# A change to a kernel

A Trainium2 kernel in raw Bass. Each change is traced through the code before it is run; then its result is given, and at the end why.

## The inputs

From the reference program:

~~~python
D_MODEL = 1024
BATCH = 1
SEQ = 256
DEPTH = 2
N_EVEN = (DEPTH + 1) // 2
N_ODD = DEPTH // 2
D_FF = 2816
NORM_EPS = 1e-6
ATTN_HEADS = 8
HEAD_DIM = 64
ATTN_WIDTH = ATTN_HEADS * HEAD_DIM
ROT_DIM = HEAD_DIM // 4
ROPE_THETA = 500000.0
MOBA_BLOCK = 256
MOBA_TOPK = 3
MOBA_Q_CHUNK = 32
LRU_WIDTH = 512
LRU_HEADS = 8
LRU_HEAD_DIM = LRU_WIDTH // LRU_HEADS
LRU_CONV = 4
LRU_C = 8.0
AB_IN = 3 * ATTN_WIDTH + 2 * LRU_WIDTH
AB_OUT = ATTN_WIDTH + LRU_WIDTH
SC_WIDTH = D_MODEL
SC_CONV = 3
DEPTH_2 = 1
GRID_W = 64
CTX_LEN = 256
MIX_WIDTH = D_MODEL
FOURIER_HEAD_DIM = 64
FOURIER_WIDTH = MIX_WIDTH // 4
FOURIER_HEADS = FOURIER_WIDTH // FOURIER_HEAD_DIM
SSD_WIDTH = MIX_WIDTH - FOURIER_WIDTH
SSD_HEAD_DIM = 64
SSD_HEADS = SSD_WIDTH // SSD_HEAD_DIM
SSD_GROUPS = 4
SSD_STATE = 128
GROUP_STATE = SSD_GROUPS * SSD_STATE
CONV_WIDTH = 3
CHUNK = 128
N_MOD = 9
MACARON_WEIGHT = 0.5
EPS = 1e-6
CONV_DIM = GROUP_STATE + SSD_WIDTH + GROUP_STATE
_drawn_inputs = setup_inputs
def setup_inputs(seed=0):
    out = dict(first_inputs(seed))
    for name, value in second_inputs(seed + 1).items():
        if name != "x":
            out[name + "_2"] = value
    return out
def setup_inputs(seed=0):
    import zlib
    import numpy as np
    out = dict(_drawn_inputs(seed))
    spreads = {}
    factors = {'lru_gate_a_b': 27.893,
     'lru_gate_x_b': 8.0,
     'ctx_2': 35.912,
     'ada_b_2': 3.429,
     'ffn1_norm_pre_2': 2.83,
     'ffn1_norm_post_2': 3.506,
     'conv_b_2': 8.0,
     'd_skip_2': 30.123,
     'ffn2_norm_pre_2': 3.141,
     'ffn2_norm_post_2': 3.976,
     'c_ctx_2': 4.283}
    for name, (base, spread) in spreads.items():
        noise = np.random.default_rng([zlib.crc32(name.encode()), seed]).standard_normal(out[name].shape)
        drawn = base * np.exp(spread * noise) if base else spread * noise
        out[name] = jnp.asarray(drawn.astype(out[name].dtype))
    for name, factor in factors.items():
        out[name] = (out[name] * factor).astype(out[name].dtype)
    return out
~~~

## The kernel

This version passes the check below. Parts that the changes do not touch are left out, as marked.

~~~python
from contextlib import ExitStack
import numpy as np
import concourse.bass as bass
from concourse import mybir
F32 = mybir.dt.float32
F32R = mybir.dt.float32r
ACT = mybir.ActivationFunctionType
ALU = mybir.AluOpType
AX = mybir.AxisListType
P = 128
D = 1024
KT = D // P
# ... lines 13 to 19 stand in the diff
HEADS, HD = 8, 64
HALF_ROT = HD // 8
LRU_W = 512
LT = LRU_W // P
LRU_CONV = 4
LRU_C = 8.0
SC_CONV = 3
# ... lines 27 to 29 left out
GW = SSD_W // SSD_G
HPG = SSD_H // SSD_G
FOURIER = 256
XBC_T = (512 + SSD_W + 512) // P
CM_T, XS_T, BM_T = 0, 4, 10
NDT = 2 * SSD_H
N_MOD = 9
EPS = 1e-6
# ... lines 38 to 46 stand in the diff
for _name, _n in PHASES:
    BASE[_name] = NSLOT
    NSLOT += _n
SUB = [name for name, _ in PHASES]
FFNS = [s for s, name in enumerate(SUB) if "ffn" in name]
# ... lines 52 to 57 left out
EARLY = [s for s in range(1, len(SUB)) if SOURCE[s] != s - 1]
READY = [s for s in EARLY if s in FFNS and s - 1 in FFNS]
LEFT = {s: 2 if s in WITH_POST else 0 for s in range(len(SUB))}
NORMS = [("pre", 0, t) for t in range(TT)]
for _s in range(len(SUB)):
# ... lines 63 to 67 left out
for _s in range(len(SUB)):
# ... lines 69 to 72 left out
X_NEW_N = {s: 2 * TT * (i + 1) for i, s in enumerate(WITH_POST)}
FIRST_N = {}
# ... lines 75 to 85 stand in the diff
        def sem(name):
            return stack.enter_context(nc.semaphore(name))
        raw = sb("raw", [P, RING, SLOT])
        w_hi = sb("w_hi", [P, RING, SLOT], F32R)
        w_lo = sb("w_lo", [P, RING, SLOT], F32R)
        hT_hi = sb("hT_hi", [P, KT, TOK], F32R)
        hT_lo = sb("hT_lo", [P, KT, TOK], F32R)
        actT_hi = sb("actT_hi", [P, 2, TOK], F32R)
        actT_lo = sb("actT_lo", [P, 2, TOK], F32R)
# ... lines 95 to 99 left out
        shift_row = sb("shift_row", [P, D])
        post_row = sb("post_row", [P, D])
        mod_row = sb("mod_row", [P, D])
# ... lines 103 to 107 left out
        arena = sb("arena", [P, 13580])
        ident = sb("ident", [P, P])
        lru_cols = sb("lru_cols", [P, LT, 8])
        rope = sb("rope", [P, TT, 2, HALF_ROT])
        sc_cols = sb("sc_cols", [P, KT, SC_CONV])
        ssd_cols = sb("ssd_cols", [P, XBC_T, 4])
        ssd_rows = sb("ssd_rows", [P, 2 * NDT + SSD_H])
        ssd_norm = sb("ssd_norm", [P, SSD_W])
        tri = sb("tri", [P, 2, TT, TOK])
# ... lines 117 to 125 stand in the diff
        neg_a = sb("neg_a", [P, NDT])
# ... lines 127 to 131 left out
        gu = stack.enter_context(nc.psum_tensor("gu", [P, TT, 512], F32))
        tp = stack.enter_context(nc.psum_tensor("tp", [P, TT, 512], F32))
        def part(at, *shape):
            n = int(np.prod(shape))
            v = arena[:, at:at + n]
            if len(shape) == 2:
                v = v.rearrange("p (a b) -> p a b", a=shape[0])
# ... lines 139 to 148 stand in the diff
        gelu = part(2060, LT, TOK)
# ... lines 150 to 161 left out
        causal = mod_row[:, 0:3 * P]
        lru_tmp = mod_row[:, 384:416].rearrange("p (q i) -> p q i", q=8)
        soft = mod_row[:, 416:480].rearrange("p (q h t) -> p q h t", q=4, h=HEADS)
        gate_bd = shift_row[:].rearrange("p (g i c) -> p g i c", g=2, i=LT)
# ... lines 166 to 184 left out
        landed = [sem(f"landed_{r}") for r in range(RING)]
        hi_ready, lo_ready, slot_used = sem("hi_ready"), sem("lo_ready"), sem("slot_used")
        consts, late_consts, c_loaded, ctx_loaded, x_loaded, stored = sem("consts"), sem("late_consts"), sem("c_loaded"), sem("ctx_loaded"), sem("x_loaded"), sem("stored")
        row_pre, row_post, pre_mod, post_mod = sem("row_pre"), sem("row_post"), sem("pre_mod"), sem("post_mod")
        halves = sem("halves")
        ssq_ready, rstd_ready, x_new, xn_ready = sem("ssq_ready"), sem("rstd_ready"), sem("x_new"), sem("xn_ready")
        hT_psum, hT_hi_ready, hT_lo_ready = sem("hT_psum"), sem("hT_hi_ready"), sem("hT_lo_ready")
        first_tok = sem("first_tok")
# ... lines 193 to 200 stand in the diff
        lru_tanh, lru_decay, lru_ratio, lru_root, rec_ready = sem("lru_tanh"), sem("lru_decay"), sem("lru_ratio"), sem("lru_root"), sem("rec_ready")
        roped, qkT_psum, qkT_hi, qkT_lo = sem("roped"), sem("qkT_psum"), sem("qkT_hi"), sem("qkT_lo")
        scores_done, masked_ready, exp_ready = sem("scores_done"), sem("masked_ready"), sem("exp_ready")
        expT_psum, expT_ready, attn_psum, attn_ready = sem("expT_psum"), sem("expT_ready"), sem("attn_psum"), sem("attn_ready")
        sc_gate, sc_mixed = sem("sc_gate"), sem("sc_mixed")
        dt_z, dt_exp, dta_ready, a_exp = sem("dt_z"), sem("dt_exp"), sem("dta_ready"), sem("a_exp")
        p_psum, p_ready, p_arg, p_exp = sem("p_psum"), sem("p_ready"), sem("p_arg"), sem("p_exp")
        pads, xbc_evac, conv_done, xbc_ready = sem("pads"), sem("xbc_evac"), sem("conv_done"), sem("xbc_ready")
        tokT_psum, tok_ready, xdt_ready = sem("tokT_psum"), sem("tok_ready"), sem("xdt_ready")
        state_psum, state_ready, wide_ready = sem("state_psum"), sem("state_ready"), sem("wide_ready")
        four_psum, four_ready = sem("four_psum"), sem("four_ready")
        yoff_psum, yoff_used, cb_psum, cb_ready = sem("yoff_psum"), sem("yoff_used"), sem("cb_psum"), sem("cb_ready")
# ... lines 213 to 219 stand in the diff
            return ctx_x if s in CTX else x
        def dn_bank(b):
# ... lines 222 to 231 stand in the diff
            return gu[:, half, :] if t and SUB[s] in APART else tp[:, half, :]
        def half_of(half):
            return slice(half * D // 2, (half + 1) * D // 2)
        x_cols = dn[:, :, :].rearrange("p t d -> p (t d)")
# ... lines 236 to 252 stand in the diff
            sp.wait_ge(stored, 16 * TT)
        def slot_landed(eng, n, it=0):
            eng.wait_ge(landed[n % RING], 16 * (n // RING + 1) + 16 * it)
        @block.tensor
        def _(pe):
            def transposed(s, t):
                if t and SUB[s] not in APART:
                    pe.wait_ge(hT_lo_ready, 2 * (TT * s + t))
                for half in range(2):
                    pe.wait_ge(xn_ready, 2 * (TT * s + t) + half + 1)
                    for q in range(4):
                        k = 4 * half + q
                        m = pe.transpose(in_bank(s, t, half)[:, q * P:(q + 1) * P], xn[:, t, k * P:(k + 1) * P], ident[:])
                    m.then_inc(hT_psum, 1)
# ... lines 267 to 291 left out
            def down_slot(n, a_hi, a_lo, k, tiles, start, stop, it=0, used=True):
                pe.wait_ge(lo_ready, n + 1 + RING * it)
                r = n % RING
                for t in tiles:
                    for half in range(2):
                        c = slice(512 * half, 512 * (half + 1))
                        for q, (a, w) in enumerate(((a_hi, w_hi), (a_lo, w_hi), (a_hi, w_lo))):
                            m = pe.matmul(dn[:, t, c], a[:, k, t * P:(t + 1) * P], w[:, r, c],
                                          start=start and q == 0, stop=stop and q == 2)
                        if stop and (half == 0 or not used):
                            m.then_inc(first_tok, 1)
                if used:
                    m.then_inc(slot_used, 1)
            def out_proj(n, order, parts, first=True):
# ... lines 306 to 308 left out
                for t in range(TT):
# ... lines 310 to 327 stand in the diff
            def first_slots(s, n0, between=None):
# ... lines 329 to 343 left out
            def ffn(s, n0):
                c0 = FFNS.index(s) * STEPS
                end = LAST[s] - 2
                def act_transposed(c, it=0, bank=tp[:, 0, :]):
                    pe.wait_ge(act_ready, TT * (c + 1) + TT * it)
                    for t in range(TT):
                        for kk in range(2):
                            m = pe.transpose(bank[:, kk * TOK + t * P:kk * TOK + (t + 1) * P],
                                             act_tok[:, t, kk * P:(kk + 1) * P], ident[:])
                    m.then_inc(actT_psum, 1)
                def gate_up(n, r=0):
                    for si in range(4):
                        wide_slot(n + si, si, range(TT), gu, it=r)
                def down(n, c, first=False, r=0, it=0):
# ... lines 358 to 415 stand in the diff
                down_slot(end + 1, a_hi, a_lo, 1, [0], False, True, used=False)
# ... lines 417 to 420 left out
            def ab(s, n0):
# ... lines 422 to 578 left out
            def ssd(s, n0):
# ... lines 580 to 662 left out
                out_proj(n0 + 25, range(2, KT), [MIX0["ssd"] + MIX_SSD] * KT, first=False)
# ... lines 664 to 671 stand in the diff
        def _(act):
            def copy(o, i, done, **kw):
                act.activation(o, i, ACT.Copy, **kw).then_inc(done, 1)
# ... lines 675 to 681 left out
            def after_slots(n, count, it=0):
                for q in range(count):
                    upper(n + q + RING, it)
# ... lines 685 to 695 left out
            def in_squares(s, tiles=range(TT)):
                for t in tiles:
                    for half in range(2):
                        if SOURCE[s] is not None:
                            act.wait_ge(x_new, X_NEW_N[SOURCE[s]] - 2 * TT + 2 * t + half + 1)
                        else:
                            act.wait_ge(ctx_loaded if s in CTX else x_loaded, 16)
                        c = half_of(half)
                        act.activation(xn[:, t, c], stream_of(s)[:, t, c], ACT.Square, scale=1.0 / D ** 0.5,
                                       accum_out=ssq[:, t, half:half + 1]).then_inc(ssq_ready, 1)
            def in_upper(s, tiles=range(TT)):
                for t in tiles:
                    for half in range(2):
# ... lines 709 to 719 stand in the diff
                    act.wait_ge(actT_psum, c + 1 + it)
                    copy(o[:, 0:2, :], bank.rearrange("p (k c) -> p k c", k=2), actT_hi_ready)
                def gate(t):
                    act.activation(silu[:, t, :], gu[:, t, 0:FS], ACT.Silu).then_inc(silu_ready, 1)
                def gates(n, r=0):
                    act.wait_ge(slot_used, n + 4 + RING * r)
                    gate(0)
                    gate(1)
                def step(j, it=0):
# ... lines 729 to 739 left out
                    elif j == STEPS - 1:
                        after_slots(n + 3, 2)
                        act_upper(c0 + STEPS - 1, o=last_act(s)[0])
# ... lines 743 to 765 stand in the diff
                else:
# ... lines 767 to 769 left out
                    act.wait_ge(slot_used, n0 + 4)
                    gate(1)
                after_slots(n0 + 3, 1)
# ... lines 773 to 793 stand in the diff
                    for i in range(LT):
                        act.activation(o[:, i, :], dn[:, g, i * TOK:(i + 1) * TOK], ACT.Sigmoid,
                                       bias=lru_cols[:, i, 5 + g:6 + g]).then_inc(gates_ready, 1)
# ... lines 797 to 802 left out
            def ab(s, n0):
                act.wait_ge(late_consts, ALL_LATE)
                act.wait_ge(lam_z, 1)
                act.activation(lru_tmp[:, 1, :], lru_tmp[:, 1, :], ACT.Exp).then_inc(lam_exp, 1)
                after_slots(n0, 4)
# ... lines 808 to 814 stand in the diff
                    copy(lx[:, 2 * pair:2 * pair + 2, LRU_CONV - 1:],
                         dn[:, 0, pair * 512:(pair + 1) * 512].rearrange("p (i c) -> p i c", i=2), ab_evac)
                for pair in range(2):
                    after_slots(n0 + 8 + 2 * pair, 2)
                    act.wait_ge(slot_used, n0 + 8 + 2 * pair + 2)
# ... lines 820 to 924 left out
            def ssd(s, n0):
# ... lines 926 to 969 left out
                for t in range(TT):
# ... lines 971 to 974 left out
# ... lines 975 to 984 stand in the diff
# ... lines 985 to 1003 left out
        def _(dve):
            steps = [0]
            def then(ins):
                steps[0] += 1
                ins.then_inc(dve_step, 1)
                dve.wait_ge(dve_step, steps[0])
# ... lines 1010 to 1016 left out
            def after_slots(n, count, it=0):
                for q in range(count):
                    rest(n + q + RING, it)
# ... lines 1020 to 1048 left out
            def normalised(s, tiles=range(TT)):
                for t in tiles:
                    dve.wait_ge(rstd_ready, NORM_N["pre", s, t])
                    if s in MOD:
                        dve.wait_ge(pre_mod, PRE_MOD_N[s])
                    else:
                        dve.wait_ge(row_pre, PRE_DMA_N[s])
                    for half in range(2):
                        c = half_of(half)
                        m = dve.scalar_tensor_tensor(xn[:, t, c], stream_of(s)[:, t, c], rstd[:, t:t + 1], pre_row[:, c],
                                                     ALU.mult, ALU.mult)
                        if s in MOD:
                            then(m)
                            m = dve.tensor_tensor(xn[:, t, c], xn[:, t, c], shift_row[:, c], ALU.add)
                        m.then_inc(xn_ready, 1)
# ... lines 1064 to 1069 left out
            def log1p(tiles):
# ... lines 1071 to 1075 left out
                then(dve.tensor_scalar(acc, s2, 1.0 / 17, None, ALU.mult))
# ... lines 1077 to 1095 stand in the diff
                    dve.wait_ge(actT_hi_ready, c + 1 + it)
                    lower(o[1][:, 0:2, :], bank.rearrange("p (k c) -> p k c", k=2), o[0][:, 0:2, :], actT_lo_ready)
# ... lines 1098 to 1100 left out
                def gates(c, it=0):
                    gated(c, 0, it)
# ... lines 1103 to 1111 stand in the diff
                        act_lower(c0 + STEPS - 1, bank=gu[:, 0, :])
                        in_lower(s + 1, [1])
                    elif j == STEPS - 1:
                        after_slots(n + 3, 2)
                        act_lower(c0 + STEPS - 1, o=last_act(s))
# ... lines 1117 to 1139 stand in the diff
                    after_slots(n0 + 2, 2)
# ... lines 1141 to 1145 left out
                if s == TAIL:
                    dve.wait_ge(p_exp, 1)
                    then(dve.tensor_tensor(exp_p[:, :, :], exp_p[:, :, :], dt[:, :, :], ALU.mult))
# ... lines 1149 to 1169 stand in the diff
                then(dve.tensor_scalar(lru_tmp[:, 0, :], lam, -1.0, None, ALU.mult))
# ... lines 1171 to 1174 left out
                then(dve.scalar_tensor_tensor(lru_tmp[:, 5, :], lru_tmp[:, 4, :], 2.0, lru_tmp[:, 5, :], ALU.mult, ALU.add))
# ... lines 1176 to 1182 stand in the diff
                for j in range(LRU_CONV):
# ... lines 1184 to 1333 left out
            def ssd(s, n0):
# ... lines 1335 to 1397 left out
                for t in range(TT):
# ... lines 1399 to 1401 left out
                    dve.wait_ge(mix_hi, MIX0["ssd"] + 3 + 2 * t)
# ... lines 1403 to 1411 stand in the diff
            rest(2)
# ... lines 1413 to 1431 left out
        def _(pool):
            steps = [0]
            def then(ins):
                steps[0] += 1
                ins.then_inc(pool_step, 1)
                pool.wait_ge(pool_step, steps[0])
            def inverse_root(kind, s, t):
                eps = EPS / 0.25 if kind == "post" and s in FFNS else EPS
                c = slice(t + (2 if kind == "post" else 0), t + (2 if kind == "post" else 0) + 1)
                pool.wait_ge(ssq_ready, 2 * NORM_N[kind, s, t] - 1)
                pool.tensor_scalar(ms[:, c], ssq[:, c, 0], eps, None, ALU.add).then_inc(pool_step, 1)
                pool.wait_ge(ssq_ready, 2 * NORM_N[kind, s, t])
                steps[0] += 1
                pool.wait_ge(pool_step, steps[0])
# ... lines 1446 to 1458 stand in the diff
                    pool.wait_ge(pre_mod, PRE_MOD_N[s])
            def rows_out(s):
# ... lines 1461 to 1481 stand in the diff
            for s, name in enumerate(SUB):
                if s in EARLY and s - 1 in WITH_POST:
                    pool.wait_ge(x_new, X_NEW_N[s - 1])
                if s in WITH_POST:
# ... lines 1486 to 1506 stand in the diff
                    for t in range(TT):
# ... lines 1508 to 1511 left out
                if s in WITH_POST:
                    for t in range(TT):
# ... lines 1514 to 1522 stand in the diff
    return w.reshape(KT, P, -1, P).transpose(2, 1, 0, 3).reshape(-1, SLOT)
# ... lines 1524 to 1527 left out
def swiglu_slots(w_gate, w_up, w_down):
    slots = []
    for j in range(STEPS):
        c = slice(j * FS, (j + 1) * FS)
        slots.append(wide(np.concatenate([w_gate[:, c], w_up[:, c]], axis=1)))
        if j:
            slots.append(w_down[(j - 1) * FS:j * FS])
    slots.append(w_down[(STEPS - 1) * FS:])
    return slots
def mixed_columns(w, which):
    return np.concatenate([columns(w[:, c:c + P]) for c in which])
def kernel(x, ffn1_w_gate, ffn1_w_up, ffn1_w_down, ffn2_w_gate, ffn2_w_up, ffn2_w_down, norm_pre,
# ... lines 1540 to 1544 left out
           ffn2_w_gate_2, ffn2_w_up_2, ffn2_w_down_2):
# ... lines 1546 to 1561 stand in the diff
        "ctx_ffn": first,
# ... lines 1563 to 1571 left out
    stream = np.concatenate([w for name, _ in PHASES for w in phases[name]])
# ... lines 1573 to 1579 left out
    pre, post = (np.stack([norms[name][q] for name in SUB]) for q in range(2))
# ... lines 1581 to 1586 left out
    def tiles(v):
        return np.moveaxis(v.reshape(*v.shape[:-1], -1, P), (-1, -2), (0, 1))
    lru_cols = np.concatenate([tiles(lru_conv_w[0])] + [tiles(v.reshape(1, LRU_W)) for v in
                              (lru_conv_b[0], lru_gate_a_b[0], lru_gate_x_b[0], lru_lambda[0])], axis=2)
# ... lines 1591 to 1596 left out
    by_tile = lambda m: m.reshape(TT, P, TOK).transpose(1, 0, 2)
    small_arrays = {
# ... lines 1599 to 1603 left out
        "sc_cols": tiles(c_conv_w[0]),
        "ssd_cols": np.concatenate([tiles(conv_w_2[0]), tiles(conv_b_2)], axis=2),
        "tri": np.stack([by_tile(pos[:, None] <= pos[None, :]), by_tile(pos[:, None] >= pos[None, :])], axis=1),
# ... lines 1607 to 1627 stand in the diff
    return results.results[0]["out"].reshape(1, TOK, D)
~~~

## The check

Each version is built for the chip and then run in the instruction-level simulator with its race detector on. The run must end, and the outputs must be finite and agree with the reference within bounds. A version can fail by a data race, a semaphore race, a deadlock, NaN or inf, wrong values, a read of memory that it has not written, or a refusal by the build. The simulator fills memory that was never written with NaN and refuses most reads of bytes that still belong to an earlier tile. The race detector takes semaphore waits and drains, with what follows from them, as order. Queue order serves between TensorE's matmuls and transposes, except in the row-tile case below; on another engine it does not order a compute instruction's write after an earlier compute instruction's read, whatever the distance. It also counts as data races, when nothing orders them, two engines on one PSUM bank and 32-partition quadrant, reads included; two matmuls from different row tiles of one tiling mode into one bank and quadrant; and two Pool instructions in which different Q7 cores both read or both write the same 16 partitions, the cores being counted from each operand's start partition. A wait on an engine's compute instruction covers its earlier compute instructions. Most reads of SBUF or PSUM bytes last written under another tensor's name are refused, padding included.

## Change 1, to the kernel above

~~~diff
--- before.py
+++ after.py
@@ -13,7 +13,6 @@
 TOK = 256
 TT = TOK // P
 WARM = 18
-LOW = 32
 FF = 2816
 FS = 256
 STEPS = FF // FS
@@ -38,9 +37,11 @@
 SLOT = 1024
 RING = 6
 SLOTS_FFN = 6 * STEPS
-ADA_CH = N_MOD * D // 512
-ADA_FIRST = 3
-PHASES = [("ffn_0", SLOTS_FFN + 4 * ADA_CH), ("ab", 28), ("ffn_1", SLOTS_FFN),
+ADA_N = N_MOD * D // P
+ADA_Q = D // P
+ADA_RING = 2
+ADA_GROUP = ADA_N // 3
+PHASES = [("ffn_0", SLOTS_FFN), ("ab", 28), ("ffn_1", SLOTS_FFN),
           ("ctx_ffn", SLOTS_FFN), ("ffn_2", SLOTS_FFN), ("sc", 32), ("ctx_mix", 11), ("ffn_3", SLOTS_FFN),
           ("ffn_4", SLOTS_FFN), ("ssd", 31), ("ffn_5", SLOTS_FFN)]
 BASE, NSLOT = {}, 0
@@ -75,11 +76,17 @@
 for _s in range(len(SUB)):
     for _k in (["gu"] if _s in FFNS and _s not in READY else []) + (["dn"] if _s in WITH_POST else []):
         FIRST_N[_k, _s] = max(FIRST_N.values(), default=0) + (1 if _k == "gu" else 3)
+ADA_IN = {}
+for _s in FFNS[:4]:
+    for _j in range(2 if _s == 0 else 1, STEPS):
+        _done = sum(len(v) for v in ADA_IN.values())
+        ADA_IN[_s, _j] = list(range(_done, min(_done + 2, ADA_N)))
+ADA_TURN = {(FFNS[1], 6): 0, (FFNS[2], 8): 1, (FFNS[3], 9): 2}
 LAST = [BASE[name] + dict(PHASES)[name] for name in SUB]
 APART = ("sc", "ctx_mix")
 MIX_AB, MIX_SC, MIX_SSD = 3, 2, 5
 MIX0 = {"ab": 0, "sc": MIX_AB, "ssd": MIX_AB + MIX_SC}
-def build(nc, weights, x_in, ctx_in, pre_rows, post_rows, small, mod, out):
+def build(nc, weights, ada_w, x_in, ctx_in, pre_rows, post_rows, small, mod, out):
     with ExitStack() as stack:
         def sb(name, shape, dt=F32):
             return stack.enter_context(nc.sbuf_tensor(name, shape, dt))
@@ -117,9 +124,8 @@
         dft_l = sb("dft_l", [P, 2, TT, TOK])
         dft_d = sb("dft_d", [P, 2, P])
         fourier_bd = sb("fourier_bd", [P, 2, P])
-        c_cols = sb("c_cols", [P, 2, KT])
-        silu_c = sb("silu_c", [P, 2, KT])
-        c_split = sb("c_split", [P, KT, 64], F32R)
+        mod_cols = sb("mod_cols", [P, ADA_N, 2])
+        ada_bias = sb("ada_bias", [2 * ADA_GROUP, 3, P])
         dt_tmp = sb("dt_tmp", [P, 6, TT * NDT])
         dt = sb("dt", [P, TT, NDT])
         dta = sb("dta", [P, TT, NDT])
@@ -139,10 +145,10 @@
             elif len(shape) == 3:
                 v = v.rearrange("p (a b c) -> p a b c", a=shape[0], b=shape[1])
             return v
-        mod_bias = arena[0:2, 0:N_MOD * D]
-        mod_sum = arena[0:2, N_MOD * D:N_MOD * D + 1536]
-        mod_out = arena[0:2, N_MOD * D + 1536:N_MOD * D + 3072]
-        mod_low = mod_row[0:2, 480:992]
+        ada_raw = part(0, ADA_RING, D)
+        ada_out = part(2 * D, 2, D)
+        c_row = part(8204, 2, D)
+        mod_t = dt_tmp[0:2 * ADA_GROUP, :, :].rearrange("p a b -> p (a b)")[:, 0:P]
         ctx_x = arena[:, 11532:11532 + TT * D].rearrange("p (t d) -> p t d", t=TT)
         lx = part(0, LT, TOK + LRU_CONV - 1)
         xc = part(1036, LT, TOK)
@@ -193,8 +199,9 @@
         silu_ready, act_ready = sem("silu_ready"), sem("act_ready")
         actT_psum, actT_hi_ready, actT_lo_ready = sem("actT_psum"), sem("actT_hi_ready"), sem("actT_lo_ready")
         dve_step, pool_step = sem("dve_step"), sem("pool_step")
-        c_ready, c_split_ready = sem("c_ready"), sem("c_split_ready")
-        ada_low, ada_out, ada_biased, ada_stored = sem("ada_low"), sem("ada_out"), sem("ada_biased"), sem("ada_stored")
+        c_ready = sem("c_ready")
+        ada_landed = [sem(f"ada_landed_{q}") for q in range(ADA_RING)]
+        ada_used, mod_turned, mod_biased, ada_stored = sem("ada_used"), sem("mod_turned"), sem("mod_biased"), sem("ada_stored")
         mixT_psum, mix_hi, mix_lo = sem("mixT_psum"), sem("mix_hi"), sem("mix_lo")
         ab_evac, xc_ready, gates_done, gates_ready = sem("ab_evac"), sem("xc_ready"), sem("gates_done"), sem("gates_ready")
         lam_z, lam_exp, lru_c_ready = sem("lam_z"), sem("lam_exp"), sem("lru_c_ready")
@@ -213,7 +220,7 @@
         rows_psum, arg_ready, dec_ready, g_ready = sem("rows_psum"), sem("arg_ready"), sem("dec_ready"), sem("g_ready")
         row_split_hi, row_split, y_taken, y_gated = sem("row_split_hi"), sem("row_split"), sem("y_taken"), sem("y_gated")
         y_psum, gsq_ready, gr_ready, y_ready = sem("y_psum"), sem("gsq_ready"), sem("gr_ready"), sem("y_ready")
-        late_tiles = {"ada_b": mod_bias, "lru_cols": lru_cols, "rope": rope, "causal": causal, "sc_cols": sc_cols, "ssd_cols": ssd_cols,
+        late_tiles = {"ada_b": ada_bias, "lru_cols": lru_cols, "rope": rope, "causal": causal, "sc_cols": sc_cols, "ssd_cols": ssd_cols,
                       "tri": tri, "dft_l": dft_l, "dft_d": dft_d, "fourier_bd": fourier_bd, "gate_bd": gate_bd}
         ALL_LATE = 16 * (len(late_tiles) + 2)
         def stream_of(s):
@@ -222,10 +229,8 @@
             return dn[:, b // 2, (b % 2) * 512:(b % 2) * 512 + 512]
         def any_bank(b):
             return dn_bank(b) if b < 4 else gu[:, b - 4, :] if b < 6 else tp[:, b - 6, :]
-        def ada_bank(m):
-            return dn_bank(m) if m < ADA_FIRST else tp[:, 1, :]
         def last_act(s):
-            return (actT_hi, actT_lo) if s == 0 or s + 1 in READY else (hT_hi, hT_lo)
+            return (actT_hi, actT_lo) if s + 1 in READY else (hT_hi, hT_lo)
         def xbc_bank(turn, p):
             return dn_bank(p % 4) if turn else any_bank([4, 5, 0, 1, 2][p])
         def in_bank(s, t, half):
@@ -236,17 +241,29 @@
         block = stack.enter_context(nc.Block())
         @block.sync
         def _(sp):
-            def load(n_first, r, it):
-                n = n_first + r
+            def load(n):
+                if n >= NSLOT:
+                    return
                 if n >= RING:
-                    sp.wait_ge(lo_ready, n - RING + 1 + RING * it)
-                sp.dma_start(raw[:, r, :], weights[bass.ts(n + RING * it, P), :]).then_inc(landed[r], 16)
+                    sp.wait_ge(lo_ready, n - RING + 1)
+                sp.dma_start(raw[:, n % RING, :], weights[bass.ts(n, P), :]).then_inc(landed[n % RING], 16)
+            def ada_load(i):
+                if i == len(sum([ADA_IN[k] for k in ADA_IN if k[0] == 0], [])):
+                    sp.wait_ge(rec_ready, 1)
+                if i >= ADA_RING:
+                    sp.wait_ge(ada_used, i - ADA_RING + 1)
+                sp.dma_start(ada_raw[:, i % ADA_RING, :], ada_w[bass.ts(i, P), :]).then_inc(ada_landed[i % ADA_RING], 16)
             sp.dma_start(x[:], x_in.rearrange("(t p) d -> p t d", p=P)).then_inc(x_loaded, 16)
-            for r in range(RING):
-                load(0, r, 0)
-            with sp.Fori(0, NSLOT // RING - 1) as it:
-                for r in range(RING):
-                    load(RING, r, it)
+            for n in range(RING):
+                load(n)
+            for s, name in enumerate(SUB):
+                for n in range(BASE[name], LAST[s]):
+                    load(n + RING)
+                    at = n - BASE[name] - 4
+                    if s in FFNS and at % 6 in (1, 4):
+                        slots = ADA_IN.get((s, at // 6 + 1), [])
+                        if at % 6 // 3 < len(slots):
+                            ada_load(slots[at % 6 // 3])
             for t in range(TT):
                 sp.wait_ge(x_new, X_NEW_N[len(SUB) - 1] - 2 * TT + 2 * t + 2)
                 sp.dma_start(out[t * P:(t + 1) * P, :], x[:, t, :]).then_inc(stored, 16)
@@ -310,18 +327,6 @@
                     for i, k in enumerate(order[-2:]):
                         pe.wait_ge(mix_lo, parts[k])
                         down_slot(n + len(order) - 2 + i, hT_hi, hT_lo, k, [t], False, i == 1, used=t == 1)
-            def ada_chunk(n, m, it=0, r=0):
-                if m >= ADA_FIRST:
-                    pe.wait_ge(ada_out, m + ADA_FIRST * it)
-                for si in range(4):
-                    pe.wait_ge(lo_ready, n + si + 1 + RING * r)
-                    for kk in range(2):
-                        k = 2 * si + kk
-                        for q, w in enumerate((w_hi, w_lo)):
-                            mm = pe.matmul(ada_bank(m)[0:64, :], c_split[:, k, :],
-                                           w[:, (n + si) % RING, kk * 512:(kk + 1) * 512],
-                                           start=k == 0 and q == 0, stop=k == KT - 1 and q == 1)
-                    mm.then_inc(slot_used, 1)
             def keep_warm(count, o=tp[:, 1, :]):
                 for _ in range(count):
                     pe.matmul(o, hT_hi[:, 2, 0:P], hT_hi[:, 2:4, :].rearrange("p k c -> p (k c)")[:, 0:o.shape[1]], start=True, stop=True)
@@ -358,58 +363,44 @@
                     pe.wait_ge(actT_lo_ready, c + 1 + it)
                     for kk in range(2):
                         down_slot(n + kk, actT_hi, actT_lo, kk, range(TT), first and kk == 0, False, it=r)
+                def mod_transposed(group):
+                    pe.wait_ge(ada_used, ADA_GROUP * (group + 1))
+                    cols = mod_cols[:, ADA_GROUP * group:ADA_GROUP * (group + 1), :].rearrange("p i v -> p (i v)")
+                    pe.transpose(tp[0:2 * ADA_GROUP, 1, 0:P], cols, ident[:]).then_inc(mod_turned, 1)
                 def step(j, it=0):
                     n = n0 + 4 + 6 * (j - 1)
                     act_transposed(c0 + j - 1, it)
                     gate_up(n, it)
+                    if (s, j) in ADA_TURN:
+                        mod_transposed(ADA_TURN[s, j])
                     if j == 1:
                         if s == TAIL:
                             context_states()
                         if s in EARLY:
                             pe.wait_ge(x_new, X_NEW_N[max(WITH_POST[:WITH_POST.index(s)])])
                     down(n + 4, c0 + j - 1, j == 1, it, it)
-                def steps_with_ada(n, j, m, first=False, it=0):
-                    r, i2 = 4 * it, 2 * it
-                    gate_up(n, r)
-                    ada_chunk(n + 4, m, it, r)
-                    down(n + 8, c0 + j - 1, first, r, i2)
-                    act_transposed(c0 + j, i2)
-                    gate_up(n + 10, r)
-                    ada_chunk(n + 14, m + 1, it, r)
-                    down(n + 18, c0 + j, False, r, i2)
-                    act_transposed(c0 + j + 1, i2)
-                    ada_chunk(n + 20, m + 2, it, r)
                 if s in READY:
                     gate_up(n0)
                 else:
                     first_slots(s, n0, context_x_tokens if s == TAIL else None)
                     if s == TAIL:
                         context_b_tokens()
-                if s == 0:
-                    pe.wait_ge(c_split_ready, 1)
-                    for m in range(ADA_FIRST):
-                        if m == ADA_FIRST - 1:
-                            act_transposed(c0)
-                        ada_chunk(n0 + 4 + 4 * m, m)
-                    steps_with_ada(n0 + 16, 1, ADA_FIRST, first=True)
-                    with pe.Fori(0, STEPS // 2 - 1) as it:
-                        steps_with_ada(n0 + 40, 3, 2 * ADA_FIRST, it=it)
+                for j in range(1, STEPS - 1):
+                    step(j)
+                act_transposed(c0 + STEPS - 2)
+                gate_up(end - 6)
+                pe.wait_ge(actT_lo_ready, c0 + STEPS - 1)
+                if any(k[0] == s for k in ADA_TURN):
+                    pe.wait_ge(mod_biased, 1 + max(g for k, g in ADA_TURN.items() if k[0] == s))
+                if s + 1 in READY:
+                    transposed(s + 1, 0)
+                    down(end - 2, c0 + STEPS - 2)
+                    act_transposed(c0 + STEPS - 1, bank=gu[:, 0, :])
+                    transposed(s + 1, 1)
                 else:
-                    step(1)
-                    with pe.Fori(0, STEPS - 3) as it:
-                        step(2, it)
-                    act_transposed(c0 + STEPS - 2)
-                    gate_up(end - 6)
-                    pe.wait_ge(actT_lo_ready, c0 + STEPS - 1)
-                    if s + 1 in READY:
-                        transposed(s + 1, 0)
-                        down(end - 2, c0 + STEPS - 2)
-                        act_transposed(c0 + STEPS - 1, bank=gu[:, 0, :])
-                        transposed(s + 1, 1)
-                    else:
-                        down_slot(end - 2, actT_hi, actT_lo, 0, range(TT), False, False)
-                        act_transposed(c0 + STEPS - 1)
-                        down_slot(end - 1, actT_hi, actT_lo, 1, range(TT), False, False)
+                    down_slot(end - 2, actT_hi, actT_lo, 0, range(TT), False, False)
+                    act_transposed(c0 + STEPS - 1)
+                    down_slot(end - 1, actT_hi, actT_lo, 1, range(TT), False, False)
                 pe.wait_ge(actT_lo_ready, c0 + STEPS)
                 a_hi, a_lo = last_act(s)
                 down_slot(end, a_hi, a_lo, 0, [0], False, False, used=False)
@@ -664,8 +655,6 @@
             pe.wait_ge(consts, 16)
             for s, name in enumerate(SUB):
                 if s and s not in EARLY:
-                    if s == 1:
-                        pe.wait_ge(ada_out, ADA_CH)
                     keep_warm(WARM)
                 {"ctx_mix": ctx_mix, "ab": ab, "sc": sc, "ssd": ssd}.get(name, ffn)(s, BASE[name])
         @block.scalar
@@ -709,11 +698,6 @@
                         act.wait_ge(hT_psum, 2 * (TT * s + t) + half + 1)
                         copy(hT_hi[:, 4 * half:4 * half + 4, t * P:(t + 1) * P],
                              in_bank(s, t, half).rearrange("p (k c) -> p k c", k=4), hT_hi_ready)
-            def ada_lower(n, m, r=0):
-                act.wait_ge(slot_used, n + RING * r)
-                if 0 < m < ADA_FIRST:
-                    act.wait_ge(ada_out, m)
-                copy(mod_low, ada_bank(m)[LOW:LOW + 2, :], ada_low)
             def ffn(s, n0):
                 c0 = FFNS.index(s) * STEPS
                 def act_upper(c, it=0, o=actT_hi, bank=tp[:, 0, :]):
@@ -743,23 +727,6 @@
                         after_slots(n + 5, 1)
                     else:
                         after_slots(n + 3, 3, it)
-                def steps_with_ada(n, j, it=0):
-                    r, i2 = 4 * it, 2 * it
-                    after_slots(n, 3, r)
-                    gates(n, r)
-                    after_slots(n + 3, 4, r)
-                    ada_lower(n + 8, ADA_FIRST, r)
-                    after_slots(n + 7, 3, r)
-                    act_upper(c0 + j, i2)
-                    after_slots(n + 10, 3, r)
-                    gates(n + 10, r)
-                    after_slots(n + 13, 4, r)
-                    ada_lower(n + 18, ADA_FIRST, r)
-                    after_slots(n + 17, 3, r)
-                    act_upper(c0 + j + 1, i2)
-                    after_slots(n + 20, 3, r)
-                    ada_lower(n + 24, ADA_FIRST, r)
-                    after_slots(n + 23, 1, r)
                 if s in READY:
                     after_slots(n0, 3)
                     gates(n0)
@@ -773,21 +740,13 @@
                 if s == TAIL:
                     context_b_tokens()
                 if s == 0:
-                    for m in range(ADA_FIRST):
-                        if m == ADA_FIRST - 1:
-                            act_upper(c0)
-                        after_slots(n0 + 4 + 4 * m, 4)
-                        ada_lower(n0 + 8 + 4 * m, m)
-                    steps_with_ada(n0 + 16, 1)
-                    with act.Fori(0, STEPS // 2 - 1) as it:
-                        steps_with_ada(n0 + 40, 3, it)
-                else:
-                    step(1)
-                    with act.Fori(0, STEPS - 3) as it:
-                        step(2, it)
-                    if s + 1 in READY:
-                        in_squares(s + 1)
-                    step(STEPS - 1)
+                    act.wait_ge(c_loaded, 32)
+                    act.activation(c_row[:, :, :], c_row[:, :, :], ACT.Silu).then_inc(c_ready, 1)
+                for j in range(1, STEPS - 1):
+                    step(j)
+                if s + 1 in READY:
+                    in_squares(s + 1)
+                step(STEPS - 1)
             def lru_gates():
                 for g, o in enumerate((rgate, igate)):
                     act.wait_ge(gates_done, g + 1)
@@ -808,7 +767,7 @@
                 act.wait_ge(slot_used, n0 + 4)
                 for t in range(TT):
                     copy(qk[:, t, 0:HEADS, :], gu[:, t, :].rearrange("p (h d) -> p h d", h=HEADS), ab_evac, scale=HD ** -0.5)
-                act.wait_ge(ada_stored, 16 * (ADA_CH // ADA_FIRST))
+                act.wait_ge(ada_used, len(sum([ADA_IN[k] for k in ADA_IN if k[0] == 0], [])))
                 for pair in range(2):
                     after_slots(n0 + 4 + 2 * pair, 2)
                     act.wait_ge(slot_used, n0 + 4 + 2 * pair + 2)
@@ -975,10 +934,7 @@
                     copy(hT_hi[:, 6:8, c], gu[:, t, 0:TOK].rearrange("p (k c) -> p k c", k=2), mix_hi)
                 after_slots(n0 + 23, 6)
             act.dma_start(ident[:], small["ident"]).then_inc(consts, 16)
-            act.dma_start(c_cols[:], small["c_cols"]).then_inc(c_loaded, 16)
             in_squares(0)
-            act.wait_ge(c_loaded, 16)
-            act.activation(silu_c[:], c_cols[:], ACT.Silu).then_inc(c_ready, 1)
             upper(0)
             in_upper(0, [0])
             upper(1)
@@ -1077,19 +1033,20 @@
                 for k in range(15, 2, -2):
                     then(dve.scalar_tensor_tensor(acc, acc, 1.0 / k, s2, ALU.add, ALU.mult))
                 then(dve.scalar_tensor_tensor(acc, acc, 1.0, s1, ALU.add, ALU.mult))
-            def split_c():
-                dve.wait_ge(c_ready, 1)
-                dve.wait_ge(halves, 2)
-                for v in range(2):
-                    then(dve.tensor_copy(c_split[:, :, v], silu_c[:, v, :]))
-                    m = dve.tensor_tensor(c_split[:, :, LOW + v], silu_c[:, v, :], c_split[:, :, v].bitcast(F32), ALU.subtract)
-                m.then_inc(c_split_ready, 1)
-            def ada_sum(m, group, it=0):
-                dve.wait_ge(ada_low, m + 1 + ADA_FIRST * it)
+            def ada_sums(i):
+                dve.wait_ge(ada_landed[i % ADA_RING], 16 * (i // ADA_RING + 1))
+                if i:
+                    dve.wait_ge(ada_used, i)
+                w = ada_raw[:, i % ADA_RING, :]
+                rows = (0, 1) if i < 5 * ADA_Q else (0,)
+                for v in rows:
+                    m = dve.tensor_tensor_reduce(ada_out[:, v, :], w, c_row[:, v, :], 1.0, 0.0, ALU.mult, ALU.add, mod_cols[:, i, v:v + 1])
+                m.then_inc(ada_used, 1)
+            def mod_rows(group):
+                dve.wait_ge(mod_turned, group + 1)
                 if group:
-                    dve.wait_ge(ada_biased, group + it)
-                at = m % ADA_FIRST * 512
-                dve.tensor_tensor(mod_sum[:, at:at + 512], ada_bank(m)[0:2, :], mod_low, ALU.add).then_inc(ada_out, 1)
+                    dve.wait_ge(ada_stored, 16 * group)
+                dve.tensor_tensor(mod_t, tp[0:2 * ADA_GROUP, 1, 0:P], ada_bias[:, group, :], ALU.add).then_inc(mod_biased, 1)
             def ffn(s, n0):
                 c0 = FFNS.index(s) * STEPS
                 def act_lower(c, it=0, o=(actT_hi, actT_lo), bank=tp[:, 0, :]):
@@ -1103,9 +1060,16 @@
                     gated(c, 1, it)
                 def step(j, it=0):
                     n = n0 + 4 + 6 * (j - 1)
+                    ada = ADA_IN.get((s, j), [])
                     act_lower(c0 + j - 1, it)
+                    if ada:
+                        ada_sums(ada[0])
                     after_slots(n, 3, it)
                     gates(c0 + j, it)
+                    if ada[1:]:
+                        ada_sums(ada[1])
+                    if (s, j) in ADA_TURN:
+                        mod_rows(ADA_TURN[s, j])
                     if j == STEPS - 1 and s + 1 in READY:
                         in_lower(s + 1, [0])
                         after_slots(n + 3, 3)
@@ -1117,23 +1081,6 @@
                         after_slots(n + 5, 1)
                     else:
                         after_slots(n + 3, 3, it)
-                def steps_with_ada(n, j, m, it=0):
-                    r, i2, group = 4 * it, 2 * it, m // ADA_FIRST
-                    after_slots(n, 3, r)
-                    gates(c0 + j, i2)
-                    after_slots(n + 3, 4, r)
-                    ada_sum(m, group, it)
-                    after_slots(n + 7, 3, r)
-                    act_lower(c0 + j, i2)
-                    after_slots(n + 10, 3, r)
-                    gates(c0 + j + 1, i2)
-                    after_slots(n + 13, 4, r)
-                    ada_sum(m + 1, group, it)
-                    after_slots(n + 17, 3, r)
-                    act_lower(c0 + j + 1, i2)
-                    after_slots(n + 20, 3, r)
-                    ada_sum(m + 2, group, it)
-                    after_slots(n + 23, 1, r)
                 if s in READY:
                     after_slots(n0, 2)
                     gates(c0)
@@ -1149,21 +1096,13 @@
                     dve.wait_ge(tok_ready, TT)
                     x_times(exp_p)
                 if s == 0:
-                    for m in range(ADA_FIRST):
-                        if m == ADA_FIRST - 1:
-                            act_lower(c0)
-                        after_slots(n0 + 4 + 4 * m, 4)
-                        ada_sum(m, 0)
-                    steps_with_ada(n0 + 16, 1, ADA_FIRST)
-                    with dve.Fori(0, STEPS // 2 - 1) as it:
-                        steps_with_ada(n0 + 40, 3, 2 * ADA_FIRST, it)
-                else:
-                    step(1)
-                    with dve.Fori(0, STEPS - 3) as it:
-                        step(2, it)
-                    if s + 1 in READY:
-                        normalised(s + 1)
-                    step(STEPS - 1)
+                    dve.wait_ge(c_ready, 1)
+                    dve.memset(mod_cols[:, 5 * ADA_Q:, 1:2], 0.0)
+                for j in range(1, STEPS - 1):
+                    step(j)
+                if s + 1 in READY:
+                    normalised(s + 1)
+                step(STEPS - 1)
             def ab(s, n0):
                 dve.wait_ge(late_consts, ALL_LATE)
                 lam = lru_cols[:, :, 7]
@@ -1176,7 +1115,7 @@
                 dve.tensor_scalar(lru_tmp[:, 6, :], lru_tmp[:, 5, :], LRU_C, None, ALU.mult)
                 dve.tensor_scalar(lru_tmp[:, 7, :], lru_tmp[:, 5, :], -LRU_C, None, ALU.mult).then_inc(lru_c_ready, 1)
                 after_slots(n0, 4)
-                dve.wait_ge(ada_stored, 16 * (ADA_CH // ADA_FIRST))
+                dve.wait_ge(ada_used, len(sum([ADA_IN[k] for k in ADA_IN if k[0] == 0], [])))
                 then(dve.memset(lx[:, :, 0:LRU_CONV - 1], 0.0))
                 after_slots(n0 + 4, 4)
                 dve.wait_ge(ab_evac, 4)
@@ -1403,9 +1342,7 @@
                     lower(hT_lo[:, 6:8, c], gu[:, t, 0:TOK].rearrange("p (k c) -> p k c", k=2), hT_hi[:, 6:8, c], mix_lo)
                 after_slots(n0 + 23, 6)
             dve.memset(neg_half[:], -0.5).then_inc(halves, 1)
-            dve.memset(c_split[:].bitcast(F32), 0.0).then_inc(halves, 1)
             normalised(0)
-            split_c()
             rest(0)
             in_lower(0, [0])
             rest(1)
@@ -1446,13 +1383,15 @@
                 then(pool.tensor_tensor(ms[:, c], ms[:, c], ssq[:, c, 1], ALU.add))
                 pool.tensor_tensor(rstd[:, c], ms[:, c], neg_half[:, 0:1], ALU.pow).then_inc(rstd_ready, 1)
             def mod_vector(v, q):
-                return mod[v, q * D:(q + 1) * D].partition_broadcast(P)
+                return mod[q * ADA_Q:(q + 1) * ADA_Q, v, :].partition_broadcast(P)
+            def by_tile(row):
+                return row[:].rearrange("p (i j) -> p i j", i=ADA_Q)
             def rows_in(s):
                 pool.dma_start(pre_row[:], pre_rows[s, :].partition_broadcast(P)).then_inc(row_pre, 16)
                 if s in MOD:
                     v, shift, scale, _ = MOD[s]
-                    pool.dma_start(shift_row[:], mod_vector(v, shift)).then_inc(row_pre, 16)
-                    pool.dma_start(mod_row[:], mod_vector(v, scale)).then_inc(row_pre, 16)
+                    pool.dma_start(by_tile(shift_row), mod_vector(v, shift)).then_inc(row_pre, 16)
+                    pool.dma_start(by_tile(mod_row), mod_vector(v, scale)).then_inc(row_pre, 16)
                     pool.wait_ge(row_pre, PRE_DMA_N[s])
                     then(pool.tensor_scalar(mod_row[:], mod_row[:], 1.0, None, ALU.add))
                     pool.tensor_tensor(pre_row[:], pre_row[:], mod_row[:], ALU.mult).then_inc(pre_mod, 1)
@@ -1461,21 +1400,16 @@
                 pool.dma_start(post_row[:], post_rows[s, :].partition_broadcast(P)).then_inc(row_post, 16)
                 if s in MOD:
                     v, _, _, gate = MOD[s]
-                    pool.dma_start(mod_row[:], mod_vector(v, gate)).then_inc(row_post, 16)
+                    pool.dma_start(by_tile(mod_row), mod_vector(v, gate)).then_inc(row_post, 16)
                     pool.wait_ge(row_post, POST_DMA_N[s])
                     pool.tensor_tensor(post_row[:], post_row[:], mod_row[:], ALU.mult).then_inc(post_mod, 1)
                     pool.wait_ge(post_mod, POST_MOD_N[s])
             def pre_roots(s):
                 for t in range(TT):
                     inverse_root("pre", s, t)
-            def ada_group(g):
-                pool.wait_ge(ada_out, ADA_FIRST * (g + 1))
-                if g:
-                    pool.wait_ge(ada_stored, 16 * g)
-                cols = slice(g * ADA_FIRST * 512, (g + 1) * ADA_FIRST * 512)
-                pool.tensor_tensor(mod_out, mod_sum, mod_bias[:, cols], ALU.add).then_inc(ada_biased, 1)
-                pool.wait_ge(ada_biased, g + 1)
-                pool.dma_start(mod[:, cols], mod_out).then_inc(ada_stored, 16)
+            def ada_store(g):
+                pool.wait_ge(mod_biased, g + 1)
+                pool.dma_start(mod[g * ADA_GROUP:(g + 1) * ADA_GROUP, :, :].rearrange("i v j -> (i v) j"), mod_t).then_inc(ada_stored, 16)
             pool.wait_ge(halves, 1)
             rows_in(0)
             pre_roots(0)
@@ -1486,21 +1420,24 @@
                     rows_out(s)
                 pool.wait_ge(xn_ready, 2 * TT * (s + 1))
                 if s == 0:
+                    for v in range(2):
+                        pool.dma_start(c_row[:, v, :], small["c_rows"][v, :].partition_broadcast(P)).then_inc(c_loaded, 16)
                     for tile_name, tile in late_tiles.items():
-                        source = small[tile_name]
-                        if tile_name == "ada_b":
-                            source = source[0, :].partition_broadcast(2)
-                        pool.dma_start(tile if tile_name in ("ada_b", "gate_bd", "causal") else tile[:], source).then_inc(late_consts, 16)
+                        pool.dma_start(tile if tile_name in ("gate_bd", "causal") else tile[:], small[tile_name]).then_inc(late_consts, 16)
                     pool.dma_start(ssd_rows[:], small["ssd_rows"][0, :].partition_broadcast(P)).then_inc(late_consts, 16)
                     pool.dma_start(ssd_norm[:], small["ssd_norm"][0, :].partition_broadcast(P)).then_inc(late_consts, 16)
                     pool.wait_ge(late_consts, ALL_LATE)
                     rows_in(1)
-                    for g in range(ADA_CH // ADA_FIRST - 1):
-                        ada_group(g)
                 if s == SOURCE[CTX[0] - 1] + 1:
                     pool.dma_start(ctx_x, ctx_in.rearrange("(t p) d -> p t d", p=P)).then_inc(ctx_loaded, 16)
+                if s == FFNS[1]:
+                    ada_store(0)
+                    pool.wait_ge(ada_stored, 16)
                 if 0 < s < len(SUB) - 1:
                     rows_in(s + 1)
+                    if s in FFNS[2:4]:
+                        ada_store(FFNS.index(s) - 1)
+                        pool.wait_ge(ada_stored, 16 * FFNS.index(s))
                     if s + 1 in EARLY:
                         pre_roots(s + 1)
                 if name == "ssd":
@@ -1514,9 +1451,6 @@
                         inverse_root("post", s, t)
                 if s + 1 < len(SUB) and s + 1 not in EARLY:
                     pre_roots(s + 1)
-                if s == 0:
-                    ada_group(ADA_CH // ADA_FIRST - 1)
-                    pool.wait_ge(ada_stored, 16 * (ADA_CH // ADA_FIRST))
 def wide(w):
     return w.reshape(KT // 2, 2, P, 512).transpose(0, 2, 1, 3).reshape(KT // 2 * P, SLOT)
 def columns(w):
@@ -1546,16 +1480,8 @@
     first = swiglu_slots(ffn1_w_gate_2[0], ffn1_w_up_2[0], ffn1_w_down_2[0])
     w_in, dt_at = w_in_2[0], 4 * 256 + 512 + SSD_W + 512
     ab, c_in = ab_w_in[0], c_w_in[0]
-    ada = [wide(ada_w_2[0][:, 512 * i:512 * (i + 1)]) for i in range(ADA_CH)]
-    zero = swiglu_slots(ffn1_w_gate[0], ffn1_w_up[0], ffn1_w_down[0])
-    among = [zero[0]] + ada[:ADA_FIRST]
-    for i in range(STEPS // 2):
-        a, b, c = ada[ADA_FIRST * (i + 1):ADA_FIRST * (i + 2)]
-        up_a, down_a, up_b, down_b = zero[4 * i + 1:4 * i + 5]
-        among += [up_a, a, down_a, up_b, b, down_b, c]
-    among.append(zero[-1])
     phases = {
-        "ffn_0": among,
+        "ffn_0": swiglu_slots(ffn1_w_gate[0], ffn1_w_up[0], ffn1_w_down[0]),
         "ab": [wide(ab[:, 0:512]), columns(ab[:, 1536:2560]), wide(ab[:, 512:1024]), wide(ab[:, 1024:1536])]
         + [ab_w_out[0][512:], ab_w_out[0][:512]],
         "ffn_1": swiglu_slots(ffn2_w_gate[0], ffn2_w_up[0], ffn2_w_down[0]),
@@ -1607,21 +1533,21 @@
         "dft_l": np.stack([by_tile(np.cos(turn_l) / 16), by_tile(np.sin(turn_l) / 16)], axis=1),
         "dft_d": np.stack([np.kron(np.eye(2), np.cos(turn_d) / 8), np.kron(np.eye(2), -np.sin(turn_d) / 8)], axis=1),
         "fourier_bd": pairs(fourier_w_2[0]),
-        "c_cols": np.concatenate([tiles(c_2), tiles(c_ctx_2[None, :])], axis=2).transpose(0, 2, 1),
+        "c_rows": np.concatenate([c_2, c_ctx_2[None, :]]),
         "ssd_rows": np.concatenate([dt_bias_2.reshape(1, NDT), a_log_2.reshape(1, NDT), d_skip_2.reshape(1, SSD_H)], axis=1),
         "ssd_norm": ssd_norm_2,
-        "ada_b": ada_b_2,
+        "ada_b": np.repeat(ada_b_2[0].reshape(3, ADA_GROUP, 1, P), 2, axis=2).reshape(3, 2 * ADA_GROUP, P).transpose(1, 0, 2),
     }
     import concourse.bacc as bacc
     from concourse.bass_utils import run_bass_kernel_spmd
     nc = bacc.Bacc("TRN2", target_bir_lowering=False, num_devices=1)
-    arrays = {"weights": stream, "x_in": x[0], "ctx_in": ctx_2[0], "pre_rows": pre, "post_rows": post}
+    arrays = {"weights": stream, "ada_w": ada_w_2[0].T, "x_in": x[0], "ctx_in": ctx_2[0], "pre_rows": pre, "post_rows": post}
     arrays.update(small_arrays)
     arrays = {name: np.ascontiguousarray(v, dtype=np.float32) for name, v in arrays.items()}
     aps = {name: nc.dram_tensor("in_" + name, v.shape, F32, kind="ExternalInput").ap() for name, v in arrays.items()}
-    mod = nc.dram_tensor("mod", [2, N_MOD * D], F32, kind="Internal").ap()
+    mod = nc.dram_tensor("mod", [ADA_N, 2, P], F32, kind="Internal").ap()
     out = nc.dram_tensor("out", [TOK, D], F32, kind="ExternalOutput").ap()
-    build(nc, aps["weights"], aps["x_in"], aps["ctx_in"], aps["pre_rows"], aps["post_rows"],
+    build(nc, aps["weights"], aps["ada_w"], aps["x_in"], aps["ctx_in"], aps["pre_rows"], aps["post_rows"],
           {name: aps[name] for name in small_arrays}, mod, out)
     nc.compile()
     results = run_bass_kernel_spmd(nc, [{"in_" + name: v for name, v in arrays.items()}], core_ids=[0])
~~~

### Trace

1. Inventory, in diff order.
   - Constants: LOW and ADA_CH go. ADA_N=72, ADA_Q=8, ADA_RING=2, ADA_GROUP=24; ffn_0 shrinks to 66 slots.
   - Schedules: ADA_IN and ADA_TURN are new.
   - Buffers: mod_cols, ada_bias; ada_raw, ada_out, c_row in the arena; mod_t over dt_tmp.
   - Semaphores: ada_landed[2], ada_used, mod_turned, mod_biased; four old ones go.
   - last_act(0) becomes hT. The SP queue is unrolled and gains ada_load.
   - PE: ada_chunk goes; mod_transposed into tp bank 1; steps unrolled.
   - ACT: Silu of c_row, a wait in ab. DVE: ada_sums, mod_rows, a memset.
   - Pool: c_row loads, ada_store, new mod layout. Host: ada_w transposed, c_rows, ada_b, mod shape.

2. ADA_IN. FFNS starts 0, 2, 3, 4. Sub 0 takes j=2..10: 9×2=18 tiles. Sub 2 takes 18..37, sub 3 takes 38..57, sub 4 starts at 58 and reaches 71 at j=7; j=8..10 get empty lists. All 72 are covered. `if ada:` handles the empties.

3. Turn thresholds. Group 0 needs ada_used 24: sub 2, j=3 handles 22 and 23, the turn is at j=6. Group 1 needs 48: sub 3, j=5 handles 46, 47; turn at 8. Group 2 needs 72: sub 4, j=7; turn at 9. PE's loop `range(1, STEPS - 1)` is 1..9, so all three turns are issued.

4. SP order: can ada_load sit behind a weight load that needs DVE to move on? For step j with n=n0+4+6(j-1), the first ada_load follows load(n+7), which waits lo_ready n+2. DVE at `ada_sums(ada[0])` has already split slots through n+5, lo_ready n+6. The second follows load(n+10), lo_ready n+5; DVE has that too. The last, j=10, has n'-BASE=59 and 62, inside 66. Negative at: at=-2 gives -2%6=4 and j=0, for which get returns []. No cycle.

5. Ring of ada_raw. Load i waits ada_used i-1, so ada_sums(i-2) has completed; DVE waits ada_landed 16*(i//2+1). For i=0: 16; i=19: slot 1, 16*10; i=71: 16*36. Each slot has only one DMA in flight, so its full count means its data landed. For ada_used, DVE increments once per tile on the last op, and its wait for i orders the ada_out rewrites.

6. Arena against ab. Tiles 0..17 are consumed in sub 0. ACT waits ada_used 18 before writing lx, DVE waits it before the memset of lx. Load 18 waits `rec_ready, 1`; does one increment cover all readers of lx and xc? That load also follows load(BASE2+11), waiting lo_ready BASE2+6. DVE's rest of slot BASE2+5 comes once slot BASE2-1, ab's last projection slot, is used, so the mixed outputs and their sources are finished. DVE writes ada_out at sub 2 behind the same slots. c_row, columns 8204..10251, must survive ab; lx, xc, gelu end at 3084, and the remaining ab parts are in left-out lines. ctx_x starts at 11532, clear of it.

7. c_row. Two Pool DMAs raise c_loaded to 32; ACT waits 32, the full total. Silu increments c_ready; DVE waits it before the first sums. Pool issues them after xn_ready 4, which DVE gives in normalised(0), so ACT does not wait in a circle.

8. mod_cols before the transpose. For i<40 both columns are reduced; for i≥40 only v=0, and `memset(mod_cols[:, 5 * ADA_Q:, 1:2], 0.0)` fills the other. Group 1 covers 24..47 and includes zeros for 40..47; PE's wait on ada_used 48 covers the earlier DVE memset. The zero rows are those of the context vector for q≥5; the MOD table is left out, but the context subs are ctx_ffn and ctx_mix, the latter needing shift and scale 3 and 4.

9. Transpose. Input [128,48], output [48,128] in tp bank 1, identity [128,128]: legal, fp32. Who else touches bank 1? Input transposes at a sub's start are evacuated before gate_up uses hT. act_transposed uses bank 0. DVE reads bank 1 after mod_turned. The next PE writes to it are `transposed(s + 1, 0)` or keep_warm, and PE waits mod_biased 1+g before both. That closes the PSUM pairing.

10. mod_t. dt_tmp holds 6×48=288 per partition, 128 used. mod_rows(1) waits ada_stored 16, mod_rows(2) waits 32. Pool at sub 2 stores group 0 and waits 16; at sub 3, store 1 and 32; at sub 4, store 2 and 48. Later dt_tmp writers come after Pool's post roots of sub 4, issued after the wait on 48. DVE's tensor_tensor has one PSUM and one SBUF input, both from partition 0.

11. Pool deadlock? At sub 2 Pool blocks on mod_biased 1 until DVE step 6. Before step 6 the engines need no Pool result: pre_roots(3) serves normalised(3), after step 9. At sub 3 it blocks until step 8, and pre_roots(4) is again needed after step 9. At sub 4 it blocks until step 9; post roots come later. All satisfiable.

12. Data availability: ctx_ffn reads q=0..2, rows 0..23, group 0, stored before rows_in(3). ctx_mix reads group 1, stored in sub 3. Later subs follow the wait on 48.

13. Layout. ada_w tile i puts output 128i+p on partition p; the dot with silu(c) gives mod_cols[p,i,v]. Transposed row is 2i+v. ada_b repeated along axis 2, reshaped to 48 rows, transposed to [48,3,128], matches. mod_vector gives [P,8,128], by_tile views a row as 8×128. late_consts keeps its count, and DVE waited ALL_LATE in ab before ada_bias is read.

14. Removed code. halves 2 served split_c; Pool waits 1. ffn_0 dropped 72 slots, a multiple of 6, so ring phases stay. last_act(0)=hT: ACT writes it after slot_used of the last gate_up, as in the other ffn subs with `s + 1` not in READY; keep_warm reads k=2,3, the write covers 0,1. The wait on ada_out before it has no reader left to guard. SBUF: added 576+1536=2112 bytes, removed 64+64+2048=2176.

15. tensor_tensor_reduce takes two SBUF tensors from partition 0 and a [P,1] accumulator, fitting VectorE; the Trainium skill does not say its builder form. Values are fp32 dots of 1024 terms.

16. Forecast: no fault follows from the printed lines. Riskiest is the reuse of tp bank 1 and the arena around ab; the mod_biased wait closes the first, and rec_ready with the slot chain the second. Residual risk lies in hidden arena parts over c_row. A pass is expected.

Verdict before the run: it passes the check (chance of passing: 80 in 100).

### Result

The version passed the check. It also gave the right result on a Trainium2 chip.

## Why change 1 passed

A near version failed with a data race:

~~~text
RaceCondition: Single-core race (core 0)
WRITE(actT_hi) without proper synchronization with prior op READ(actT_hi) which is PE instruction #822, but this WRITE is only synchronized with PE instructions through #816.
Prior Instruction I-2244 :  PE Matmult out=[dt.float32@dn_set+512:[[2048, 128], [1, 512]]] in=[dt.float32r@w_lo_set+3584:[[6144, 128], [1, 512]], dt.float32r@actT_hi_set+256:[[512, 128], [1, 128]]] start_tensor_calc=False stop_tensor_calc=False tile_size=(128, 128) tile_position=(0, 0) 
[cut]
~~~

From that version to this one:

~~~diff
--- before.py
+++ after.py
@@ -231,5 +231,5 @@
             return dn_bank(b) if b < 4 else gu[:, b - 4, :] if b < 6 else tp[:, b - 6, :]
         def last_act(s):
-            return (actT_hi, actT_lo) if s == 0 or s + 1 in READY else (hT_hi, hT_lo)
+            return (actT_hi, actT_lo) if s + 1 in READY else (hT_hi, hT_lo)
         def xbc_bank(turn, p):
             return dn_bank(p % 4) if turn else any_bank([4, 5, 0, 1, 2][p])
~~~

The change could most easily have broken at the end of sub 0. Its own branch goes, and it now runs the common tail: `down_slot(end - 2, ...)`, `act_transposed(c0 + STEPS - 1)`, `down_slot(end - 1, actT_hi, actT_lo, 1, ...)`. ACT evacuates that transpose after `actT_psum`, which covers PE only through the transpose, not the `down_slot` behind it. `last_act(0)` is now `(hT_hi, hT_lo)`, so the evacuation misses the tiles still being read. The last `gate_up`, which reads hT, is covered by ACT's `slot_used, n + 4` wait.

The near version kept `s == 0 or` and wrote `actT_hi` there. Its message fits: `actT_hi_set+256` is k=1, `w_lo_set+3584` is slot 3 (63 % 6) plus 512, and `dn_set+512` is tile 0, half 1. That is the sixth matmul of `down_slot(end - 1)`, six past #816, likely the last transpose. The message names no writer; likely it is ACT's `copy` in `act_upper`.

The kernel before the change was protected by order: `down(n + 18, ...)` preceded `act_transposed(c0 + j + 1, i2)`. Subs with `s + 1 in READY`, whose last act still goes to actT, keep that order. The deciding rule, from the check's text and the message, is that a wait on an engine's compute instruction covers its earlier compute instructions, not later ones.

The trace in hindsight. Step 14 holds the deciding line: `last_act(0)=hT`, written after `slot_used` of the last `gate_up`. It clears the new target but never says why actT would fail, namely that `down_slot(end - 1)` follows the transpose; step 16 ranked bank 1 and the arena as riskiest instead. Step 6 leaves the remaining ab arena parts to left-out lines, step 8 guesses the MOD use, and step 10 rests on unseen `dt_tmp` writers. The pass settles these for the simulator, along with step 15's doubt about the builder form. The given chip run also came out right.

To carry over. When a special-cased loop is folded into a common tail, check whether the transpose whose semaphore releases the evacuation is issued before or after the last matmuls that read the buffer being overwritten.
